# A change to a kernel

A Trainium2 kernel in raw Bass. Each change is traced through the code before it is run; then its result is given, and at the end why.

## The inputs

From the reference program:

~~~python
D_MODEL = 1024
BATCH = 1
SEQ = 512
DEPTH = 2
N_A_LAYERS = DEPTH // 2
N_B_LAYERS = DEPTH - N_A_LAYERS
PLE_DIM = 256
D_FF = 4 * D_MODEL
NORM_EPS = 1e-6
RWKV_HEAD = 64
RWKV_HEADS = D_MODEL // RWKV_HEAD
DECAY_LORA = max(32, int(round(D_MODEL ** 0.5 * 1.8 / 32)) * 32)
AAA_LORA = max(32, int(round(D_MODEL ** 0.5 * 1.8 / 32)) * 32)
GATE_LORA = max(32, int(round(0.6 * D_MODEL ** 0.8 / 32)) * 32)
GN_EPS = 64e-5
DIFF_HEAD = 64
DIFF_HEADS = D_MODEL // (2 * DIFF_HEAD)
DIFF_QK = DIFF_HEADS * 2 * DIFF_HEAD
DIFF_V = DIFF_HEADS * 2 * DIFF_HEAD
Q_BLOCK = 128
N_BUCKETS = 32
MAX_DIST = 128
kernel_name = "yoco_rwkv7_diffattn_hybrid"
_drawn_inputs = setup_inputs
def setup_inputs(seed: int = 0) -> dict:
    key = jax.random.key(seed)
    ks = iter(jax.random.split(key, 40))
    nrm = lambda shape, s: jax.random.normal(next(ks), shape, jnp.float32) * s
    uni = lambda shape, lo, hi: jax.random.uniform(next(ks), shape, jnp.float32, lo, hi)
    D, NA, NB = D_MODEL, N_A_LAYERS, N_B_LAYERS
    return {
        "x": nrm((BATCH, SEQ, D), 1.0),
        "p": nrm((DEPTH, BATCH, SEQ, PLE_DIM), 1.0),
        "norm_g": 1.0 + nrm((DEPTH, 3, D), 0.05),
        "mlp_w1": nrm((DEPTH, D, D_FF), D ** -0.5),
        "mlp_w2": nrm((DEPTH, D_FF, D), D_FF ** -0.5),
        "ple_w_up": nrm((DEPTH, PLE_DIM, D), PLE_DIM ** -0.5),
        "ple_w_gate": nrm((DEPTH, D, D), D ** -0.5),
        "rwkv_mix": uni((NA, 6, D), 0.0, 1.0),
        "rwkv_w_rkvo": nrm((NA, 4, D, D), D ** -0.5),
        "rwkv_w0": uni((NA, D), -4.0, 1.0),
        "rwkv_w1": nrm((NA, D, DECAY_LORA), D ** -0.5),
        "rwkv_w2": nrm((NA, DECAY_LORA, D), 0.5 * DECAY_LORA ** -0.5),
        "rwkv_a0": nrm((NA, D), 0.1),
        "rwkv_a1": nrm((NA, D, AAA_LORA), D ** -0.5),
        "rwkv_a2": nrm((NA, AAA_LORA, D), AAA_LORA ** -0.5),
        "rwkv_g1": nrm((NA, D, GATE_LORA), D ** -0.5),
        "rwkv_g2": nrm((NA, GATE_LORA, D), GATE_LORA ** -0.5),
        "rwkv_k_k": 0.85 + nrm((NA, D), 0.05),
        "rwkv_k_a": 1.0 + nrm((NA, D), 0.05),
        "rwkv_r_k": nrm((NA, RWKV_HEADS, RWKV_HEAD), 0.1),
        "rwkv_ln_w": 1.0 + nrm((NA, D), 0.05),
        "rwkv_ln_b": nrm((NA, D), 0.02),
        "kv_norm_g": 1.0 + nrm((D,), 0.05),
        "w_k_shared": nrm((D, DIFF_QK), D ** -0.5),
        "w_v_shared": nrm((D, DIFF_V), D ** -0.5),
        "k_norm_g": 1.0 + nrm((DIFF_HEAD,), 0.05),
        "diff_w_q": nrm((NB, D, DIFF_QK), D ** -0.5),
        "diff_q_norm_g": 1.0 + nrm((NB, DIFF_HEAD), 0.05),
        "diff_lam": nrm((NB, 4, DIFF_HEAD), 0.1),
        "diff_subln_g": 1.0 + nrm((NB, 2 * DIFF_HEAD), 0.05),
        "diff_w_o": nrm((NB, DIFF_V, D), DIFF_V ** -0.5),
        "rel_bias": nrm((N_BUCKETS, DIFF_HEADS), 0.5),
    }
def setup_inputs(seed=0):
    import zlib
    import numpy as np
    out = dict(_drawn_inputs(seed))
    spreads = {}
    factors = {'rwkv_w1': 2.931,
     'rwkv_w2': 2.918,
     'rwkv_a0': 2.71,
     'rwkv_k_k': 4.864,
     'rwkv_ln_b': 4.792,
     'kv_norm_g': 2.918,
     'k_norm_g': 5.953,
     'diff_q_norm_g': 5.622,
     'diff_lam': 7.351,
     'diff_subln_g': 3.316}
    for name, (base, spread) in spreads.items():
        noise = np.random.default_rng([zlib.crc32(name.encode()), seed]).standard_normal(out[name].shape)
        drawn = base * np.exp(spread * noise) if base else spread * noise
        out[name] = __import__('jax').numpy.asarray(drawn.astype(out[name].dtype))
    for name, factor in factors.items():
        out[name] = (out[name] * factor).astype(out[name].dtype)
    return out
~~~

## The kernel

This version passes the check below. Parts that the changes do not touch are left out, as marked.

~~~python
import math
from contextlib import ExitStack
import numpy as np
import concourse.bass as bass
from concourse import mybir
F32 = mybir.dt.float32
F32R = mybir.dt.float32r
ALU = mybir.AluOpType
ACT = mybir.ActivationFunctionType
AX = mybir.AxisListType
P = 128
D = 1024
S = 512
CT = D // P
# ... lines 15 to 17 left out
HD = 64
CH = 64
QUAD = 4
NQ = CT * S // (CH * QUAD)
BL = 32
HALF = NQ // 2
# ... lines 24 to 28 left out
(V_N00, V_N01, V_N02, V_N10, V_N11, V_N12, V_KV, V_MIX, _1, _2, _3, _4, _5,
 V_W0, V_A0, V_KK, V_KA, V_LNW, V_LNB, V_RK) = range(20)
NV = 20
MIX_R, MIX_W, MIX_K, MIX_V, MIX_A, MIX_G = range(6)
C_ID, C_BONES, C_ONES = 0, 128, 256
# ... lines 34 to 37 left out
C_DGB = C_DGA + BL
C_TRS = C_DGB + BL
C_EX2 = C_TRS + 2 * CH
C_SEG = C_EX2 + P
# ... lines 42 to 49 stand in the diff
    i = np.arange(P)
    c[:, C_ID:C_ID + P] = np.eye(P)
    c[:, C_BONES:C_BONES + P] = (i[:, None] // HD) == (i[None, :] // HD)
    c[:, C_ONES:C_ONES + P] = 1
# ... lines 54 to 61 left out
    c[:, C_TRS + CH:C_TRS + 2 * CH] = s <= t
    c[:, C_SEG:C_SEG + S] = (np.arange(S) % CH != 0)[None, :]
    c[::32, C_EX2:C_EX2 + HD] = 1
# ... lines 65 to 72 stand in the diff
            c[BUCKETS, C_HOT + x] = 1
            continue
        b = n
        if n >= BUCKETS // 2:
            b = BUCKETS // 2 + int(math.log(n / (BUCKETS // 2)) / math.log(MAX_DIST / (BUCKETS // 2)) * (BUCKETS // 2) + 1e-9)
        c[min(b, BUCKETS - 1), C_HOT + x] = 1
# ... lines 79 to 89 left out
        self.wait()
N_W1, N_A1, N_G1, N_WA2, N_K, N_R, N_V, N_G2, N_WO = 0, 1, 2, 3, 4, 8, 12, 16, 17
L_MLP = (21, 74)
# ... lines 93 to 98 stand in the diff
          diff_subln_g, diff_w_o, rel_bias, consts, out):
    bias_rows = nc.dram_tensor("bias_rows", [8, 640], F32, kind="Internal").ap()
    ctx = ExitStack()
    with ctx:
# ... lines 103 to 110 left out
        ST, HIDH, HIDL, RSTD, TMP, CST = 98816, 180736, 186880, 193024, 195072, 203264
# ... lines 112 to 121 left out
        rstd = at("rstd", RSTD, [P, S])
        tmp = at("tmp", TMP, [P, 4, S])
# ... lines 124 to 130 left out
        eps_n, eps_g, eps_0 = small[:, 84:85], small[:, 85:86], small[:, 86:87]
# ... lines 132 to 137 left out
        St = at("St", ST, [P, 5, CT, S])
        LW, R_, K_, A_, V_ = range(5)
        xtok = at("xtok", ST + 2 * 16384, [P, TT, D])
        vrows = at("vrows", ST + 3 * 16384, [NV, D])
# ... lines 142 to 151 stand in the diff
        TiT = [at(f"TiT{k}", o, [P, QUAD, CH]) for k, o in enumerate((W_HI + 4096, W_LO + 12288))]
        NB = HALF * QUAD
        inv_t = at("inv_t", W_RAW, [P, BL, BL])
# ... lines 155 to 184 left out
        pb = [ctx.enter_context(nc.psum_tensor(f"pb{i}", [P, S], F32)) for i in range(8)]
# ... lines 186 to 189 left out
        ones = cst[:, C_ONES:C_ONES + P]
# ... lines 191 to 209 left out
        s.vz, s.vb, s.z_mm, s.z_ev, s.u_mm, s.u_ev, s.grown, s.h_ev, s.y_mm, s.y_ev = (
            (sem[n + "0"], sem[n + "1"])
            for n in ("vz", "vb", "z_mm", "z_ev", "u_mm", "u_ev", "grown", "h_ev", "y_mm", "y_ev"))
        def vec(c, v):
            return PV[:, c, v:v + 1]
# ... lines 215 to 243 left out
        def _(sp):
# ... lines 245 to 247 left out
            def slot_free(n):
                sp.wait_ge(s.w_lo, n - 1)
# ... lines 250 to 266 left out
            def square(w, n0):
                with sp.Fori(0, 2) as i:
                    for h in range(2):
                        sp.wait_ge(s.w_lo, n0 + 2 * i + h - 1)
                        v = block_rows(w, 2 * i + h)
                        for q in range(2):
                            sp.dma_start(cols(wraw[:, (n0 + h) % 2, :], 256)[:, 4 * q:4 * q + 4, :],
                                         v[:, 4 * q:4 * q + 4, :]).then_inc(raw[(n0 + h) % 2], 16)
            def mlp(layer, n0):
                for half in range(2):
                    m0 = n0 + 16 * half
                    with sp.Fori(0, 4) as i:
                        for h in range(2):
                            sp.wait_ge(s.w_lo, m0 + 2 * i + h - 1)
# ... lines 281 to 285 left out
                    with sp.Fori(0, 4) as i:
                        for h in range(2):
                            sp.wait_ge(s.w_lo, m0 + 2 * i + h - 1)
# ... lines 289 to 338 left out
        def _(pool):
            for i, src in ((0, k_norm_g.rearrange("(o n) -> o n", o=1)), (1, diff_q_norm_g)):
                for h in range(2):
                    pool.dma_start(hrows[i:i + 1, h * HD:(h + 1) * HD], src).then_inc(s.hrows_in, 16)
# ... lines 343 to 347 left out
            def low(n, par, rng, first):
# ... lines 349 to 356 left out
                pool.tensor_tensor(wlo[:, par, rng], wraw[:, par, rng], whi[:, par, rng].bitcast(F32),
                                   ALU.subtract).then_inc(s.w_lo, 1)
            low(0, 0, slice(0, 1024), True)
            for k in range(CT):
# ... lines 361 to 363 left out
                pool.tensor_tensor(St[:, V_, k, :], X[:, k, 3:3 + S], X[:, k, 4:4 + S], ALU.subtract).then_inc(s.dx, 1)
# ... lines 365 to 373 left out
            link = Link(pool, s.pool_link)
            pool.wait_ge(s.pe_step, 8 * N_G2)
# ... lines 376 to 394 left out
            for k in range(2):
                pool.wait_ge(s.y_mm[k], NQ - 1)
            low(N_G2, 0, slice(0, 2048), False)
            for k in range(2):
                pool.wait_ge(s.y_mm[k], NQ)
# ... lines 400 to 423 left out
        def _(pe):
            mm = pe.matmul
            def three(o, n, w, xs, first, last):
# ... lines 427 to 429 left out
                return mm(o, wl, ah, start=False, stop=last)
            def wslice(par, c0):
                return whi[:, par, c0:c0 + P], wlo[:, par, c0:c0 + P]
# ... lines 433 to 436 left out
            for c in range(CT):
# ... lines 438 to 445 left out
                for t in range(TT):
                    ins = mm(pb[c][:, t * P:(t + 1) * P], xtok[:, t, c * P:(c + 1) * P], rstd[:, t * P:(t + 1) * P],
                             start=True, stop=True)
                ins.then_inc(s.x_tr, 1)
# ... lines 450 to 457 stand in the diff
                    if x_base is not None:
                        pe.wait_ge(s.x_ready, x_base + k + 1)
                    if hook and k in hook:
# ... lines 461 to 470 left out
            pe.wait_ge(s.w_lo, 4)
            pe.wait_ge(s.lora_rdy, 4)
            for g in range(8):
                if g == 0:
                    pe.wait_ge(s.dense_a, 2)
                elif g == 1:
# ... lines 477 to 493 left out
            def kk_spread(c):
                def f():
# ... lines 496 to 499 left out
                    mm(pb[(6, 7, 4)[c % 3]][:, :], ex2[r, :], rstd[r, :], start=True, stop=True).then_inc(s.kb_ps, 1)
                return f
            def b_score(q):
                def f():
                    c0, t = units_of(q)
# ... lines 505 to 549 left out
            def kv_turn(b):
                c, t = batch(b)
                if b:
                    pe.wait_ge(s.kv_ev, b)
# ... lines 554 to 563 left out
            def k_score(q, u):
                c0, t = units_of(q)
                if u == 0:
                    if q:
                        pe.wait_ge(s.ll_ev, q)
# ... lines 569 to 575 left out
            def b_turn(q):
                c0 = QUAD * (q // HALF)
                t = slice((q % HALF) * CH, (q % HALF + 2) * CH)
                if q:
                    pe.wait_ge(s.bt_ev, q)
                else:
                    pe.wait_ge(s.nl_raw, NQ)
# ... lines 583 to 585 left out
            def lower_times(q, u):
                hf, n0 = q // HALF, QUAD * (q % HALF)
                if u == 0:
                    pe.wait_ge(s.lo_ev, q + 1)
                    if q:
                        pe.wait_ge(s.tt_ev, q)
                    else:
                        pe.wait_ge(s.nl_raw, NQ)
# ... lines 594 to 676 left out
            def solve(x, k, i):
                if i == 0:
                    pe.wait_ge(s.z_ev[x], k + 1)
                    pe.wait_ge(s.tt_ev, k + 1)
# ... lines 681 to 686 left out
            def answer_y(x, k, i):
                if i == 0:
                    pe.wait_ge(s.u_ev[x], k + 1)
                    pe.wait_ge(s.nl_mask, k + 1)
                    pe.wait_ge(s.bt_ev, k + 1)
# ... lines 692 to 784 left out
            pe.wait_ge(s.kv_ev, NQ)
            spin(F1, 384)
            spin(F1, 384)
            answer_y(1, NQ - 1, 0)
            answer_y(1, NQ - 1, 1)
            def bonus(c):
                pe.wait_ge(s.pr_rdy, c + 1)
# ... lines 792 to 820 stand in the diff
                    pe.wait_ge(s.gn_rt, 1)
                w = (whi[:, 0, c * P:(c + 1) * P], wlo[:, 0, c * P:(c + 1) * P])
                three(pb[6 + c % 2][:, :], N_G2, w, (lora_h[:, 1, :], lora_l[:, 1, :]), True, False)
# ... lines 824 to 840 stand in the diff
                        pe.wait_ge(s.dense_v, ev0 + 2 * (b - 1))
                    dense_block(n0 + b, (n0 + b) % 2, b % 2, 2, x_base if b == 0 else None, hook if b == 0 else None)
            pe.wait_ge(s.gn_sq, CT)
            pe.wait_ge(s.x2_cp, CT)
            proj(N_WO, X_Y, 8)
            def mlp(layer, n0, x_base, ev0):
                for half in range(2):
                    e = ev0 + 24 * half
                    m0 = n0 + 16 * half
                    def two_blocks(i, first):
                        for h in range(2):
                            pe.wait_ge(s.dense_v, e + 2 * (2 * i + h) - 2)
                            dense_block(m0 + 2 * i + h, (m0 + h) % 2, h, 2, x_base if h == 0 else None,
                                        {7: lambda: norm_total(4)} if first and h == 0 and half == 0 else None)
# ... lines 855 to 865 left out
                    with pe.Fori(0, 2) as i:
                        for g in range(2):
                            pe.wait_ge(s.dense_v, e + 2 * (2 * i + g) - 2)
                            for kb in range(2):
                                n = m0 + 4 * i + 2 * g + kb
                                par = (m0 + kb) % 2
                                pe.wait_ge(s.w_lo, n + 1)
# ... lines 873 to 880 left out
            def bias_by_distance():
# ... lines 882 to 885 left out
                mm(pb[6][0:8, 0:128], relb[0:BUCKETS + 1, :], hot[0:BUCKETS + 1, S:640], start=True, stop=True).then_inc(s.bv_mm, 1)
            def ple(layer, n, x_base, ev_a, ev0):
                pe.wait_ge(s.w_lo, n + 1)
# ... lines 889 to 909 left out
            def square_total(i):
# ... lines 911 to 913 left out
                if i < 12:
                    if i >= 2:
                        pe.wait_ge(s.qk_rt, i - 1)
                    mm(pb[4 + i % 2][:, :], bones, tmp[:, i % 2, :], start=True, stop=True).then_inc(s.qk_ps, 1)
# ... lines 918 to 922 left out
            def q_spread(i):
# ... lines 924 to 926 left out
                r = slice(32 * (i - 12), 32 * (i - 12) + 32)
                mm(pb[7 - i % 2][:, :], ex2[r, :], rstd[r, :], start=True, stop=True).then_inc(s.q_ps, 1)
            def qk_total(i0):
                def f():
                    square_total(i0)
                    square_total(i0 + 1)
                return f
# ... lines 934 to 940 left out
                            ins = pe.transpose(pb[6 + i % 2][:, t * P:(t + 1) * P], tmp[:, 2 + i % 2, t * P:(t + 1) * P], ident)
                        ins.then_inc(s.v_tr, 1)
                return f
# ... lines 944 to 950 stand in the diff
            for b in range(4):
                pe.wait_ge(s.dense_v, 88 + 2 * (b - 1))
                dense_block(N_Q + b, b % 2, b % 2, 2, X_Q if b == 0 else None, {5: qk_total(8 + 2 * b - 2)} if b else {5: v_turn(6)})
            def scores(i):
# ... lines 955 to 960 left out
                for cmp in range(2):
                    r = slice(HD * cmp, HD * cmp + HD)
                    mm(pb[2 * (i % 2) + cmp][:, 0:w], QT[r, h, b * P:(b + 1) * P], KT[r, h, 0:w],
# ... lines 964 to 971 left out
            def head_total(h):
                pe.wait_ge(s.o_sq, h + 1)
                mm(pb[7][0:8, :], one_col[:, 8 - h:16 - h], tmp[:, h % 2, :], start=(h == 0), stop=(h == 7)).then_inc(s.o_ps, 1)
# ... lines 975 to 1019 left out
            for c in range(CT):
                pe.wait_ge(s.upd, 8 + c + 1)
# ... lines 1022 to 1027 left out
        def _(act):
# ... lines 1029 to 1038 left out
            def high(n, par, rng=slice(0, 2048), first=False):
                act.wait_ge(raw[par], 16 * (n - par) + 32)
                if not first:
                    act.wait_ge(s.pe_step, 8 * (n - 1))
                A(whi[:, par, rng], wraw[:, par, rng], ACT.Copy).then_inc(s.w_hi, 1)
            def split_high(k, src, gain, free):
# ... lines 1045 to 1048 left out
                else:
                    A(xh[:, k, :], src, ACT.Copy, scale=gain).then_inc(s.x_hi, 1)
            def norm_root(i):
                act.wait_ge(s.norm_ps, i)
                A(rstd[:, :], pb[4][:, :], ACT.Sqrt, bias=eps_n, scale=1.0 / D).then_inc(s.norm_rt, 1)
# ... lines 1054 to 1061 left out
            A(x_rms, x_ss, ACT.Sqrt, bias=eps_n, scale=1.0 / D).then_inc(s.x_rt, 1)
            high(0, 0, slice(0, 1024), True)
            act.wait_ge(s.par_ev, 1)
            for c in range(CT):
                act.wait_ge(s.x_tr, c + 1)
                A(X[:, c, 4:4 + S], pb[c][:, :], ACT.Copy, scale=vec(c, V_N00)).then_inc(s.h_ready, 1)
# ... lines 1068 to 1080 left out
            A(rstd[0:64, :], pb[0][0:64, :], ACT.Tanh).then_inc(s.dense_a, 1)
# ... lines 1082 to 1084 left out
            A(rstd[64:128, :], pb[2][64:128, :], ACT.Copy).then_inc(s.dense_a, 1)
# ... lines 1086 to 1097 left out
            A(lora_h[96:128, 2, :], St[96:128, K_, 1, :], ACT.Copy).then_inc(s.lora_hi, 1)
            high(4, 0)
            for g in range(8):
                act.wait_ge(s.pe_step, 24 + g + 1)
                for m in range(2):
                    c = (2 * g + m) % 8
                    kind, bias = (LW, V_W0) if g < 4 else (A_, V_A0)
# ... lines 1105 to 1108 left out
            def decay_before(c):
                act.wait_ge(s.g_cum, 2 * c + 2)
                A(St[:, LW, c, :], (prep_a, prep_b)[c % 2][:, :], ACT.Exp, scale=-KAPPA).then_inc(s.dec, 1)
            def kk_square(c):
# ... lines 1113 to 1115 left out
                A(tmp[:, c % 2, :], St[:, K_, c, :], ACT.Square, scale=vec(c, V_KK)).then_inc(s.kk_sq, 1)
            def kk_root(i):
# ... lines 1118 to 1120 left out
                A(rstd[:, :], pb[4 + i][:, :], ACT.Sqrt, bias=eps_0).then_inc(s.kk_rt, 1)
            def decays(c):
# ... lines 1123 to 1126 left out
                A((prep_a, prep_b)[c % 2][:, :], St[:, R_, c, :], ACT.Exp, scale=KAPPA).then_inc(s.exps, 1)
                A(gC[:, c * 8:(c + 1) * 8], St[:, R_, c, CH - 1:S:CH], ACT.Exp, scale=-KAPPA).then_inc(s.exps, 1)
                act.wait_ge(s.exps, 3 * c + 2)
                A(St[:, R_, c, :], St[:, R_, c, :], ACT.Exp, scale=-KAPPA).then_inc(s.exps, 1)
# ... lines 1131 to 1134 left out
            for t in range(12):
# ... lines 1136 to 1148 left out
                if t < 4 or t >= 8:
                    kind, c = (K_, 2 * t) if t < 4 else (V_, 2 * (t - 8))
                    act.wait_ge(s.pe_step, 8 * (n + 1))
                    for m in range(2):
                        A(St[:, kind, c + m, :], pb[2 * (1 - t % 2) + m][:, :], ACT.Copy).then_inc(s.dense_a, 1)
# ... lines 1154 to 1177 left out
            def kv_taken(b):
# ... lines 1179 to 1190 left out
                ins.then_inc(s.kv_ev, 1)
            def b_taken(q):
                if q < HALF:
# ... lines 1194 to 1197 left out
                    A(b_rows(q, 1), b_turned(q, 1), ACT.Copy).then_inc(s.bt_ev, 1)
            def lower_taken(q):
                if q < HALF:
# ... lines 1201 to 1203 left out
                    A(Xc[:, :, 0:BL], pb[FI][:, 0:P].rearrange("p (u t) -> p u t", t=BL), ACT.Copy, scale=odd).then_inc(s.xb_ev, 1)
            def corner_taken(q):
                if q < HALF:
# ... lines 1207 to 1209 left out
                    A(TiT[q % 2][:, :, BL:CH], pb[FI][:, P:2 * P].rearrange("p (u t) -> p u t", t=BL), ACT.Copy)\
                        .then_inc(s.tt_ev, 1)
# ... lines 1212 to 1219 left out
            def take_u(x, k):
# ... lines 1221 to 1223 left out
                A(flat(Us[x]), pb[ZU[x]][:, P:2 * P], ACT.Copy).then_inc(s.u_ev[x], 1)
            def take_y(x, k):
# ... lines 1226 to 1229 left out
                A(St[:, LW, c:c + 2, units_of(k)[1]],
                  pb[HY[x]][:, 0:2 * P].rearrange("p (i t) -> p i t", t=P)[:, :, CH:P], ACT.Copy).then_inc(s.y_ev[x], 1)
            def square(c):
                if c == 0:
# ... lines 1234 to 1242 stand in the diff
            for q in range(HALF + 2, NQ):
                raw_scores(q)
            kv_taken(0)
# ... lines 1246 to 1249 left out
            for k in range(NQ):
# ... lines 1251 to 1261 left out
                if k == NQ - 1:
                    for x in range(2):
                        act.wait_ge(s.y_mm[x], NQ - 1)
                    high(N_G2, 0)
# ... lines 1266 to 1280 stand in the diff
            def square(c, slot, src_sem, src_count):
# ... lines 1282 to 1289 stand in the diff
                    split_high(k, X[:, k, 0:S], vec(k, gain), free)
            def proj(n0, ev0, gain):
                for b in range(4):
                    if n0 == N_WO or b:
                        high(n0 + b + 1, (n0 + b + 1) % 2)
# ... lines 1295 to 1298 left out
                    for m in range(2):
                        square(2 * b + m, m, s.dense_v, ev0 + 2 * b + m + 1)
            def mlp(layer, n0, ev0, ni, gain):
                for half in range(2):
                    m0 = n0 + 16 * half
                    h0 = 32 * layer + 16 * half
                    def two_blocks(i, first):
                        for h in range(2):
                            high(m0 + 2 * i + h + 1, (m0 + h + 1) % 2)
# ... lines 1308 to 1325 left out
                    else:
                        for b in range(8):
# ... lines 1328 to 1332 left out
                            if b % 2:
                                for m in range(2):
                                    square(b - 1 + m, m, s.dense_v, ev0 + 40 + b + m)
            def ple(layer, n, ni):
                high(n + 1, (n + 1) % 2)
                if layer == 0:
                    act.wait_ge(s.pe_step, 8 * n)
                    act.dma_start(hot[:, :], consts[:, C_HOT:C_HOT + 640]).then_inc(s.hot_in, 16)
# ... lines 1341 to 1345 left out
                high(n + 2, n % 2)
                for b in range(4):
                    if layer == 0 and b == 3:
                        splits(V_KV, 8 * (n + 4), 0, 6)
                    for m in range(2):
# ... lines 1351 to 1364 stand in the diff
            act.wait_ge(s.upd, 8)
            def head_square(i):
                src = KT[:, i, :] if i < 8 else q_raw(i)
# ... lines 1368 to 1372 left out
                A(tmp[:, i % 2, :], src, ACT.Square).then_inc(s.qk_sq, 1)
            def head_root(i):
                act.wait_ge(s.qk_ps, i + 1)
                A(tmp[:, i % 2, :], pb[4 + i % 2][:, :], ACT.Sqrt, bias=eps_n, scale=1.0 / HD).then_inc(s.qk_rt, 1)
# ... lines 1377 to 1422 left out
            def head_take(h):
# ... lines 1424 to 1427 left out
                if h >= 6:
                    act.wait_ge(s.o_ps, h - 1)
                    act.wait_ge(s.o_sq, h)
                    A(tmp[:, h % 2, :], pb[5 + h % 2][:, :], ACT.Square).then_inc(s.o_sq, 1)
            act.wait_ge(s.qk_ps, 16)
            A(rstd[:, :], pb[6][:, :], ACT.Sqrt, bias=eps_n, scale=1.0 / HD).then_inc(s.qk_rt, 1)
            high(N_DO + 1, 1)
            for i in range(1, 32 + 4):
                if i - 1 < 32:
                    exps(i - 1)
                if 0 <= i - 3 < 32:
                    attn_copy(i - 3)
                if i >= 8 and i % 4 == 0:
                    head_take((i - 8) // 4)
            head_take(7)
            act.wait_ge(s.o_ps, 8)
            act.wait_ge(s.rows_0, 2)
            A(rstd[0:8, :], pb[7][0:8, :], ACT.Sqrt, bias=eps_n[0:8, :], scale=1.0 / P).then_inc(s.o_rt, 1)
            act.wait_ge(s.pe_step, 8 * N_DO)
            for h in range(8):
                act.wait_ge(s.o_f, h + 1)
                split_high(h, tmp[:, 2 + h % 2, :], None, None)
            proj(N_DO, 96, V_N11)
# ... lines 1451 to 1457 left out
        def _(dve):
            link = Link(dve, s.vec_link)
            tt, stt, ts = dve.tensor_tensor, dve.scalar_tensor_tensor, dve.tensor_scalar
            dve.memset(eps_n, NORM_EPS).then_inc(s.vec_link, 1)
            dve.memset(eps_g, GN_EPS).then_inc(s.vec_link, 1)
            link.n = 2
# ... lines 1464 to 1469 left out
            dve.reciprocal(x_rms, x_rms).then_inc(s.x_rs, 1)
            dve.wait_ge(s.x_rs, 1)
            dve.wait_ge(s.cst_in, 16)
            for t in range(TT):
                ts(rstd[:, t * P:(t + 1) * P], ident, x_rms[:, t:t + 1], None, ALU.mult).then_inc(s.x_dg, 1)
# ... lines 1475 to 1503 left out
            def lora_low(dst, high, src, r):
                z = slice(64, 128) if r == slice(0, 64) else slice(0, r.start)
                tt(dst[r], src[r], high[r].bitcast(F32), ALU.subtract).then_inc(s.lora_rdy, 1)
                if z.stop:
                    ts(dst[z], src[z], 0.0, None, ALU.mult).then_inc(s.lora_rdy, 1)
# ... lines 1509 to 1525 left out
            def log_decays(c):
                if c == 0:
                    dve.wait_ge(s.cst2_in, 16)
                    dve.wait_ge(s.lora_rdy, 7)
# ... lines 1530 to 1536 left out
                tt((prep_a, prep_b)[c % 2][:, :], St[:, R_, c, :], St[:, LW, c, :], ALU.subtract).then_inc(s.g_cum, 1)
            def kk_invert(i):
                dve.wait_ge(s.kk_rt, i + 1)
                link(ts(rstd[:, :], rstd[:, :], 1e-12, None, ALU.max))
                dve.reciprocal(rstd[:, :], rstd[:, :]).then_inc(s.kk_rs, 1)
            def prep(c):
# ... lines 1543 to 1552 left out
                stt(kn, k, vec(c, V_KK), pb[(6, 7, 4)[c % 3]][:, :], ALU.mult, ALU.mult).then_inc(s.kn, 1)
# ... lines 1554 to 1556 left out
                link.wait()
# ... lines 1558 to 1562 left out
            def r_tiles(b):
                dve.wait_ge(s.pe_step, 8 * (N_R + b + 1))
                for m in range(2):
                    c = 2 * b + m
                    dve.wait_ge(s.exps, 3 * c + 3)
                    tt(St[:, R_, c, :], St[:, R_, c, :], pb[2 * (1 - b % 2) + m][:, :], ALU.mult).then_inc(s.dense_v, 1)
# ... lines 1569 to 1587 left out
            dve.wait_ge(s.vec_link, link.n)
            lk = Link(dve, s.inv_lk)
            def block_pieces(hf, i):
                if i == 0:
                    dve.wait_ge(s.nl_raw, HALF * (hf + 1))
                    if hf == 0:
                        dve.wait_ge(s.w_lo, N_V + 3)
# ... lines 1595 to 1629 left out
            def local_scores(q):
# ... lines 1631 to 1636 left out
                tt(KV[q % 4][:, :, :].rearrange("p u (b t) -> p u b t", t=CH)[:, :, 0:3:2, :],
                   pb[F2][:, :].rearrange("p (u b t) -> p u b t", b=2, t=CH), tri.rearrange("p u (b t) -> p u b t", t=CH), ALU.mult)\
                    .then_inc(s.ll_ev, 1)
# ... lines 1640 to 1644 left out
            def corner_taken(q):
                if HALF <= q < NQ:
                    dve.wait_ge(s.t5_mm, q + 1)
                    dve.wait_ge(s.u_mm[1], q - 1)
                    dve.tensor_copy(TiT[q % 2][:, :, BL:CH], pb[FI][:, P:2 * P].rearrange("p (u t) -> p u t", t=BL))\
                        .then_inc(s.tt_ev, 1)
            def b_taken(q):
                if HALF <= q < NQ:
# ... lines 1653 to 1655 left out
                    dve.tensor_copy(b_rows(q, 1), b_turned(q, 1)).then_inc(s.bt_ev, 1)
# ... lines 1657 to 1670 left out
            def bonus_product(c):
                if c == 0:
                    dve.wait_ge(s.kv_mm, NQ)
                if c >= 2:
                    dve.wait_ge(s.bon_ps, c - 1)
                stt(tmp[:, 2 + c % 2, :], St[:, R_, c, :], vec(c, V_RK), St[:, K_, c, :], ALU.mult, ALU.mult)\
                    .then_inc(s.pr_rdy, 1)
            def bonus_sum(c):
# ... lines 1679 to 1681 left out
                if c == 0:
                    dve.wait_ge(s.kv_mm, NQ)
                tt(St[:, V_, c, :], St[:, V_, c, :], pb[4 + c % 2][:, :], ALU.mult).then_inc(s.bon_v, 1)
# ... lines 1685 to 1687 left out
            dve.wait_ge(s.w_lo, N_V + 4)
# ... lines 1689 to 1697 left out
            for k in range(NQ):
# ... lines 1699 to 1713 left out
                    inverse_late(4 * k - 1)
                corner_taken(k + 1)
                if k == NQ - 1:
# ... lines 1717 to 1726 stand in the diff
            for c in range(CT):
                t = tmp[:, c % 2, :]
# ... lines 1729 to 1735 stand in the diff
                    dve.wait_ge(s.x_hi, X_Y + c - 1)
                    dve.wait_ge(s.x_ready, X_Y + c - 1)
                tt(tmp[:, 2 + c % 2, :], t, pb[6 + c % 2][:, :], ALU.mult).then_inc(s.y_fin, 1)
# ... lines 1739 to 1742 left out
            squares = [0]
            def clear_acc(i):
                if i > 1:
                    dve.wait_ge(s.norm_ps, i - 1)
                link(dve.memset(tmp[:, 3, :], 0.0))
            def add_square(slot):
                i = squares[0]
# ... lines 1750 to 1756 stand in the diff
            def splits(gain, base, k0=0, k1=CT):
                for k in range(k0, k1):
                    dve.wait_ge(s.x_hi, base + k + 1)
                    stt(xl[:, k, :], X[:, k, 0:S], vec(k, gain), xh[:, k, :].bitcast(F32), ALU.mult, ALU.subtract)\
                        .then_inc(s.x_ready, 1)
            def proj(n0, i, gain, base):
                dve.wait_ge(s.x_ready, (X_Y if i == 1 else X_O) + CT)
                clear_acc(i)
                for b in range(4):
# ... lines 1766 to 1768 left out
                    for m in range(2):
                        residual(2 * b + m, pb[2 * (b % 2) + m][:, :], old=St[:, K_, 2 * b + m, :] if i == 1 else None)
                    if b == 3:
                        splits(gain, base, 6)
                    for m in range(2):
                        add_square(m)
            def mlp(layer, n0, ev0, gain, base):
                for half in range(2):
# ... lines 1777 to 1779 left out
                    with dve.Fori(0, 4) as i:
                        for h in range(2):
                            done = 4 * i + 2 * h
                            dve.wait_ge(s.pe_step, 8 * (m0 + 2 * i + h + 1))
                            for m in range(2):
                                tt(tmp[:, m, :], pb[2 * h + m][:, :], rstd[:, :], ALU.mult).then_inc(s.dense_v, 1)
# ... lines 1786 to 1813 left out
            def ple(layer, n, ni):
# ... lines 1815 to 1819 left out
                for b in range(4):
# ... lines 1821 to 1826 left out
                    for m in range(2):
                        tt(tmp[:, m, :], pb[2 * (b % 2) + m][:, :], rstd[:, :], ALU.mult).then_inc(s.dense_v, 1)
                    for m in range(2):
# ... lines 1830 to 1832 left out
                        link(tt(tmp[:, m, :], tmp[:, m, :], UP[:, c, :], ALU.mult))
                        residual(c, tmp[:, m, :], s.upd)
                        if layer == 0 and b < 3:
# ... lines 1836 to 1843 stand in the diff
            norm_finish(1)
            mlp(0, L_MLP[0], 16, V_N02, X_P0)
            ple(0, L_MLP[0] + 32, 2)
            norm_finish(3)
            def head_norm(i):
                dve.wait_ge(s.qk_rt, i + 1)
                dve.reciprocal(tmp[:, i % 2, :], tmp[:, i % 2, :]).then_inc(s.qk_rs, 1)
                dve.wait_ge(s.qk_rs, i + 1)
                if i < 8:
                    stt(KT[:, i, :], KT[:, i, :], qk_gain, tmp[:, i % 2, :], ALU.mult, ALU.mult).then_inc(s.qk_n, 1)
# ... lines 1854 to 1858 left out
            def times_rstd(n, b, dsts, sem=s.dense_v):
                dve.wait_ge(s.pe_step, 8 * (n + 1))
                for m in range(2):
                    tt(dsts[m], pb[2 * (b % 2) + m][:, :], rstd[:, :], ALU.mult).then_inc(sem, 1)
# ... lines 1863 to 1867 left out
            for b in range(4):
# ... lines 1869 to 1874 left out
                for m in range(2):
                    tt(tmp[:, 2 + m, :], pb[2 * (b % 2) + m][:, :], rstd[:, :], ALU.mult).then_inc(s.dense_v, 1)
# ... lines 1877 to 1886 left out
            def logits(i):
# ... lines 1888 to 1890 left out
                bias = strip[:, h, 0:w]
                bias = bass.AP(bias.tensor, bias.offset + w - 1, [bias.ap[0], [-1, w]])
                for m in range(2):
                    k = 2 * (i % 3) + m
                    dve.wait_ge(s.s_mm, 2 * i + m + 1)
                    dve.tensor_tensor_reduce(out=Lg[i % 3][:, m, 0:w], in0=pb[2 * (i % 2) + m][:, 0:w], in1=bias,
                                             scale=-1.0, scalar=3.0e38, op0=ALU.add, op1=ALU.min,
# ... lines 1898 to 1906 left out
            def invert_sums(i):
                k = 2 * (i % 3)
                dve.wait_ge(s.pexp, 2 * i + 2)
                dve.reciprocal(st_r[:, k:k + 2], st_l[:, k:k + 2]).then_inc(s.rec, 1)
            dve.wait_ge(s.pe_step, 8 * N_DO)
            dve.wait_ge(s.dense_v, 96)
            for i in range(32 + 2):
# ... lines 1914 to 1917 left out
                if i == 3:
                    dve.wait_ge(s.qk_rt, 13)
                    dve.reciprocal(rstd[:, :], rstd[:, :]).then_inc(s.qk_rs, 1)
# ... lines 1921 to 1923 left out
                if i == 10:
                    dve.memset(rstd[:, :], 0.0).then_inc(s.rows_0, 1)
# ... lines 1926 to 1928 left out
            dve.reciprocal(rstd[0:8, :], rstd[0:8, :]).then_inc(s.o_rs, 1)
            for h in range(8):
# ... lines 1931 to 1935 left out
                stt(tmp[:, 2 + h % 2, :], QT[:, h, :], subg, pb[4 + h % 4][:, :], ALU.mult, ALU.mult).then_inc(s.o_f, 1)
# ... lines 1937 to 1962 left out
~~~

## The check

Each version is built for the chip and then run in the instruction-level simulator with its race detector on. The run must end, and the outputs must be finite and agree with the reference within bounds. A version can fail by a data race, a semaphore race, a deadlock, NaN or inf, wrong values, a read of memory that it has not written, or a refusal by the build. The simulator fills memory that was never written with NaN and refuses most reads of bytes that still belong to an earlier tile. The race detector takes semaphore waits and drains, with what follows from them, as order. Queue order serves between TensorE's matmuls and transposes, except in the row-tile case below; on another engine it does not order a compute instruction's write after an earlier compute instruction's read, whatever the distance. It also counts as data races, when nothing orders them, two engines on one PSUM bank and 32-partition quadrant, reads included; two matmuls from different row tiles of one tiling mode into one bank and quadrant; and two Pool instructions in which different Q7 cores both read or both write the same 16 partitions, the cores being counted from each operand's start partition. A wait on an engine's compute instruction covers its earlier compute instructions. Most reads of SBUF or PSUM bytes last written under another tensor's name are refused, padding included.

## Change 1, to the kernel above

~~~diff
--- before.py
+++ after.py
@@ -42,8 +42,8 @@
 C_END = C_SEG + S
 C_CEN = C_END
 C_SEL = C_CEN + P
-C_EXP = C_SEL + 32
-C_HOT = C_EXP + D
+C_EXP = C_SEL + 48
+C_HOT = C_EXP + 2 * P
 C_ALL = C_HOT + 640
 def shape_constants():
     c = np.zeros((P, C_ALL), np.float32)
@@ -65,8 +65,8 @@
     c[16::32, C_EX2 + HD:C_EX2 + P] = 1
     c[:, C_CEN:C_CEN + P] = np.eye(P) - ((i[:, None] // HD) == (i[None, :] // HD)) / HD
     c[i, C_SEL + 14 + i // HD] = 1
-    for h in range(D // HD):
-        c[h, C_EXP + h * HD:C_EXP + (h + 1) * HD] = 1
+    for h in range(4):
+        c[h::32, C_EXP + h * HD:C_EXP + (h + 1) * HD] = 1
     for x in range(640):
         n = x - (P - 1)
         if n < 0:
@@ -93,6 +93,9 @@
 N_KS, N_VS, N_Q, N_DO = 58, 62, 66, 70
 N_ALL = 111
 X_W, X_A, X_G, X_K, X_R, X_V, X_Y, X_M0, X_P0, X_KV, X_Q, X_O, X_M1, X_P1 = (8 * i for i in range(14))
+PE_SUMS = 22
+def added(i):
+    return i if i <= PE_SUMS else max(PE_SUMS, i - 2)
 def trunk(nc, x, p, norm_g, mlp_w1, mlp_w2, ple_w_up, ple_w_gate, rwkv_mix, rwkv_w_rkvo, rwkv_w0, rwkv_w1,
           rwkv_w2, rwkv_a0, rwkv_a1, rwkv_a2, rwkv_g1, rwkv_g2, rwkv_k_k, rwkv_k_a, rwkv_r_k, rwkv_ln_w,
           rwkv_ln_b, kv_norm_g, w_k_shared, w_v_shared, k_norm_g, diff_w_q, diff_q_norm_g, diff_lam,
@@ -142,10 +145,12 @@
         hrows = at("hrows", ST + 3 * 16384 + 4096, [3, P])
         xtok2 = at("xtok2", XX, [P, TT, D])
         gn_c = at("gn_c", ST + 3 * 16384, [P, C_HOT - C_CEN])
-        head_sel, head_exp = gn_c[:, P:P + 32], gn_c[:, P + 32:]
+        head_sel, head_exp = gn_c[:, P:P + 48], gn_c[:, P + 48:]
         centre = at("centre", CST + 4 * C_END + 4 * CT * NV + 896, [P, P])
         prep_a = at("prep_a", HIDH, [P, S])
         prep_b = at("prep_b", HIDL, [P, S])
+        y_square = (tmp[:, 0, :], tmp[:, 1, :], prep_a[:, :], prep_b[:, :])
+        RB_BANK = (0, 1, 4, 5, 2, 3, 4, 5)
         W3 = 3 * CH
         W3 = 3 * CH
         KV = [at(f"KV{k}", o, [P, QUAD, 4 * CH]) for k, o in enumerate((W_HI, W_LO + 8192, W_HI + 5120, W_LO + 13312))]
@@ -450,8 +455,17 @@
             norms = [0]
             def norm_total(bank):
                 norms[0] += 1
-                pe.wait_ge(s.acc, 8 * norms[0])
+                pe.wait_ge(s.acc, added(8 * norms[0]))
                 mm(pb[bank][:, :], ones, tmp[:, 3, :], start=True, stop=True).then_inc(s.norm_ps, 1)
+            def shared_total_six():
+                norms[0] += 1
+                pe.wait_ge(s.acc, PE_SUMS)
+                mm(pb[4][:, :], ones, tmp[:, 3, :], start=True, stop=False)
+            def shared_total_two():
+                for m in range(2):
+                    pe.wait_ge(s.sq_rdy, PE_SUMS + m + 1)
+                    ins = mm(pb[4][:, :], ones, tmp[:, m, :], start=False, stop=m == 1)
+                ins.then_inc(s.norm_ps, 1)
             def dense_block(n, par, pair, width=2, x_base=None, hook=None, rows=None):
                 pe.wait_ge(s.w_lo, n + 1)
                 for k in range(CT):
@@ -792,29 +806,15 @@
                 if c >= 2:
                     pe.wait_ge(s.bon_v, c - 1)
                 mm(pb[4 + c % 2][:, :], bones, tmp[:, 2 + c % 2, :], start=True, stop=True).then_inc(s.bon_ps, 1)
-            def variance(c):
-                pe.wait_ge(s.gn_sq, c + 1)
-                if c == 0:
+            def variances(g):
+                pe.wait_ge(s.gn_sq, 4 * g + 4)
+                if g == 0:
                     pe.wait_ge(s.gnc_in, 16)
-                mm(pb[7][0:16, :], head_sel[:, 14 - 2 * c:30 - 2 * c], tmp[:, c % 2, :], start=(c == 0), stop=(c == CT - 1))\
-                    .then_inc(s.gn_ps, 1)
-            for x in range(2):
-                pe.wait_ge(s.u_ev[x], NQ)
-                pe.wait_ge(s.y_ev[x], NQ)
-            pe.wait_ge(s.kv_ev, NQ)
-            pe.wait_ge(s.ll_ev, NQ)
-            pe.wait_ge(s.bt_ev, NQ)
-            pe.wait_ge(s.tt_ev, NQ)
-            for c in range(CT + 1):
-                if c < CT:
-                    bonus(c)
-                if c:
-                    variance(c - 1)
-            pe.wait_ge(s.gn_sq, CT)
-            pe.wait_ge(s.bon_v, CT)
-            pe.wait_ge(s.w_lo, N_G2 + 1)
-            pe.wait_ge(s.lora_rdy, 7)
-            for c in range(CT):
+                for q in range(4):
+                    ins = mm(pb[7][32 * q:32 * q + 32, :], head_sel[:, 14 - 2 * g:46 - 2 * g], y_square[q],
+                             start=(g == 0), stop=(g == 1))
+                ins.then_inc(s.gn_ps, 1)
+            def gate(c):
                 if c >= 2:
                     pe.wait_ge(s.y_fin, c - 1)
                 if c == 1:
@@ -824,17 +824,53 @@
                 w = (whi[:, 0, 1024 + c * P:1024 + (c + 1) * P], wlo[:, 0, 1024 + c * P:1024 + (c + 1) * P])
                 three(pb[6 + c % 2][:, :], N_G2, w, (lora_h[:, 2, :], lora_l[:, 2, :]), False, True)\
                     .then_inc(s.pe_step, 1)
-                pe.wait_ge(s.x2_in, 64)
+            def x_turn(c):
                 if c >= 2:
                     pe.wait_ge(s.x2_cp, c - 1)
-                else:
-                    pe.wait_ge(s.bon_v, CT)
                 for t in range(TT):
                     ins = pe.transpose(pb[2 + c % 2][:, t * P:(t + 1) * P], xtok2[:, t, c * P:(c + 1) * P], ident)
                 ins.then_inc(s.x2_tr, 1)
-                pe.wait_ge(s.gn_rs, 1)
-                mm(pb[4 + c % 2][:, :], head_exp[:, c * P:(c + 1) * P], rstd[:, :], start=True, stop=True)\
-                    .then_inc(s.rb_ps, 1)
+            def rstd_rows(c0):
+                for c in (c0, c0 + 1):
+                    q, g = c % 4, c // 4
+                    r = slice(32 * q, 32 * q + 32)
+                    mm(pb[RB_BANK[c]][:, :], head_exp[r, g * P:(g + 1) * P], rstd[r, :], start=True, stop=True)\
+                        .then_inc(s.rb_ps, 1)
+            for x in range(2):
+                pe.wait_ge(s.u_ev[x], NQ)
+                pe.wait_ge(s.y_ev[x], NQ)
+            pe.wait_ge(s.kv_ev, NQ)
+            pe.wait_ge(s.ll_ev, NQ)
+            pe.wait_ge(s.bt_ev, NQ)
+            pe.wait_ge(s.tt_ev, NQ)
+            for c in range(CT):
+                bonus(c)
+                if c == 3:
+                    variances(0)
+            variances(1)
+            pe.wait_ge(s.gn_sq, CT)
+            pe.wait_ge(s.w_lo, N_G2 + 1)
+            pe.wait_ge(s.lora_rdy, 7)
+            pe.wait_ge(s.x2_in, 64)
+            gate(0)
+            x_turn(0)
+            x_turn(1)
+            gate(1)
+            for c in range(2, 6):
+                x_turn(c)
+            pe.wait_ge(s.gn_rs, 1)
+            rstd_rows(0)
+            x_turn(6)
+            x_turn(7)
+            pe.wait_ge(s.bon_v, CT)
+            rstd_rows(2)
+            for c in range(2, CT):
+                gate(c)
+                if c == 2:
+                    pe.wait_ge(s.x2_cp, CT)
+                    rstd_rows(4)
+                if c == 5:
+                    rstd_rows(6)
             def proj(n0, x_base, ev0, hook=None):
                 for b in range(4):
                     if b >= 2:
@@ -944,7 +980,7 @@
             for b in range(4):
                 pe.wait_ge(s.dense_v, 72 + 2 * (b - 1))
                 dense_block(N_KS + b, b % 2, b % 2, 2, X_KV if b == 0 else None,
-                            {5: qk_total(2 * b - 2)} if b else {7: lambda: norm_total(4)})
+                            {5: qk_total(2 * b - 2)} if b else {6: shared_total_six, 7: shared_total_two})
             for b in range(4):
                 pe.wait_ge(s.dense_v, 80 + 2 * (b - 1))
                 dense_block(N_VS + b, b % 2, b % 2, 2, None, {5: v_turn(2 * b - 2)} if b else {5: qk_total(6)})
@@ -1234,9 +1270,9 @@
                     for x in range(2):
                         act.wait_ge(s.y_ev[x], NQ)
                     A(small[0:1, 180:181], small[0:1, 84:85], ACT.Sqrt)
-                if c >= 2:
-                    act.wait_ge(s.gn_ps, c - 1)
-                A(tmp[:, c % 2, :], St[:, LW, c, :], ACT.Square).then_inc(s.gn_sq, 1)
+                if c >= 4:
+                    act.wait_ge(s.gn_ps, 1)
+                A(y_square[c % 4], St[:, LW, c, :], ACT.Square).then_inc(s.gn_sq, 1)
             act.wait_ge(s.pe_step, 8 * N_G2)
             raw_scores(HALF)
             raw_scores(HALF + 1)
@@ -1266,15 +1302,15 @@
             take_y(1, NQ - 1)
             for c in range(CT):
                 square(c)
-                if c == 0:
+                if c == 3:
                     high(N_WO, 1)
-            act.wait_ge(s.gn_ps, CT)
-            act.wait_ge(s.rows_0, 1)
-            A(rstd[0:16, :], pb[7][0:16, :], ACT.Sqrt, bias=eps_g[0:16, :], scale=1.0 / HD).then_inc(s.gn_rt, 1)
-            act.wait_ge(s.pr_rdy, CT)
+            act.wait_ge(s.gn_ps, 2)
+            A(rstd[:, :], pb[7][:, :], ACT.Sqrt, bias=eps_g, scale=1.0 / HD).then_inc(s.gn_rt, 1)
             for c in range(CT):
+                act.wait_ge(s.pr_rdy, c + 1)
                 act.wait_ge(s.x2_tr, c + 1)
                 A(St[:, K_, c, :], pb[2 + c % 2][:, :], ACT.Copy).then_inc(s.x2_cp, 1)
+            for c in range(CT):
                 act.wait_ge(s.y_fin, c + 1)
                 split_high(c, tmp[:, 2 + c % 2, :], None, None)
             squares = [0]
@@ -1282,8 +1318,8 @@
                 i = squares[0]
                 squares[0] += 1
                 act.wait_ge(src_sem, src_count)
-                if i >= 2:
-                    act.wait_ge(s.acc, i if slot == 2 else i - 1)
+                if i >= 2 and i not in (PE_SUMS, PE_SUMS + 1):
+                    act.wait_ge(s.acc, added(i) if slot == 2 else added(i - 1))
                 A(tmp[:, slot, :], X[:, c, 0:S], ACT.Square).then_inc(s.sq_rdy, 1)
             def splits(gain, free, k0=0, k1=CT):
                 for k in range(k0, k1):
@@ -1351,14 +1387,14 @@
                         c = 2 * b + m
                         act.wait_ge(s.dense_v, 64 + 88 * layer + c + 1)
                         A(tmp[:, m, :], tmp[:, m, :], ACT.Sigmoid).then_inc(s.sig, 1)
+                    if n + 3 + b < N_ALL:
+                        high(n + 3 + b, (n + 1 + b) % 2)
                     if layer == 0 and b == 3:
                         act.wait_ge(s.upd, 8)
                         splits(V_KV, 8 * (n + 4), 6)
-                    if n + 3 + b < N_ALL:
-                        high(n + 3 + b, (n + 1 + b) % 2)
                     if layer == 0:
                         for m in range(2):
-                            square(2 * b + m, 2, s.upd, 2 * b + m + 1)
+                            square(2 * b + m, m if b == 3 else 2, s.upd, 2 * b + m + 1)
             proj(N_WO, 8, V_N01)
             mlp(0, L_MLP[0], 16, 1, V_N02)
             ple(0, L_MLP[0] + 32, 2)
@@ -1717,10 +1753,10 @@
                     bonus_product(0)
             for c in range(CT):
                 bonus_sum(c)
-            dve.memset(rstd[:, :], 0.0).then_inc(s.rows_0, 1)
-            dve.wait_ge(s.gn_rt, 1)
+                if c == 5:
+                    dve.wait_ge(s.gn_rt, 1)
+                    dve.reciprocal(rstd[:, :], rstd[:, :]).then_inc(s.gn_rs, 1)
             dve.wait_ge(s.vec_link, link.n)
-            dve.reciprocal(rstd[0:16, :], rstd[0:16, :]).then_inc(s.gn_rs, 1)
             for x in range(2):
                 dve.wait_ge(s.y_ev[x], NQ)
             dve.wait_ge(s.bon_v, CT)
@@ -1729,7 +1765,7 @@
                 dve.wait_ge(s.rb_ps, c + 1)
                 if c >= 2:
                     dve.wait_ge(s.y_fin, c - 1)
-                link(stt(t, St[:, LW, c, :], vec(c, V_LNW), pb[4 + c % 2][:, :], ALU.mult, ALU.mult))
+                link(stt(t, St[:, LW, c, :], vec(c, V_LNW), pb[RB_BANK[c]][:, :], ALU.mult, ALU.mult))
                 link(stt(t, t, vec(c, V_LNB), St[:, V_, c, :], ALU.add, ALU.add))
                 dve.wait_ge(s.pe_step, 8 * N_G2 + c + 1)
                 if c >= 2:
@@ -1750,7 +1786,7 @@
                 squares[0] += 1
                 dve.wait_ge(s.sq_rdy, i + 1)
                 if i:
-                    dve.wait_ge(s.acc, i)
+                    dve.wait_ge(s.acc, added(i))
                 tt(tmp[:, 3, :], tmp[:, 3, :], tmp[:, slot, :], ALU.add).then_inc(s.acc, 1)
             def residual(c, b, sem=s.dense_v, old=None):
                 tt(X[:, c, 0:S], X[:, c, 0:S] if old is None else old, b, ALU.add).then_inc(sem, 1)
@@ -1836,8 +1872,7 @@
                             add_square(2)
                     if layer == 0 and b == 3:
                         splits(V_KV, X_KV, 6)
-                        add_square(2)
-                        add_square(2)
+                        squares[0] += 2
                     dve.wait_ge(s.upd, 8 * layer + 2 * b + 2)
             dve.wait_ge(s.x2_cp, 8)
             proj(N_WO, 1, V_N01, X_M0)
~~~

### Trace

1. Hunks in order.
- Constants: `C_SEL` is 48 wide and `C_EXP` is 2*P wide with ones at rows `h::32`.
- `PE_SUMS = 22` and `added(i)` are new.
- `gn_c` slices change; `y_square` (tmp 0, tmp 1, prep_a, prep_b) and `RB_BANK` are new.
- PE: `norm_total` uses `added`; `shared_total_six` and `shared_total_two` use bank 4, `acc`, `sq_rdy` and `norm_ps`.
- PE: `variances(g)` replaces `variance(c)` in bank 7. `gate`, `x_turn` and `rstd_rows` are split out and reordered.
- N_KS hooks move to keys 6 and 7.
- ACT: `square(c)` writes `y_square`; the sqrt covers all of `rstd`, and its `rows_0` wait goes; `pr_rdy` is awaited per c; the copies and the splits are separate loops.
- ACT: `square` waits use `added`; in `ple`, `high` moves ahead of `splits`, and b == 3 squares go to tmp m.
- DVE: the `memset(rstd)` with its `rows_0` increment is deleted; the reciprocal moves into the `bonus_sum` loop at c == 5; `RB_BANK` is read; `added` is used; two `add_square` calls are dropped.

2. Head selection. The ones in `head_sel` stand in columns 14 and 15. For g=0 the slice is 14:46, so the hot outputs are 0 and 1; for g=1 it is 12:44, so they are 2 and 3. Both fit in 48 columns. Output rows are 32q+2g+{0,1} for c=4g+q. The other rows receive zero, so all 128 rows of bank 7 are written. `gn_c` is 128+48+256 = 432 wide, matching C_HOT-C_CEN.

3. Expansion. `head_exp[32q:32q+32, g*P:(g+1)*P]` has ones at row h and columns h*64, so g=0 takes h=0,1 and g=1 takes h=2,3. This agrees with step 2. Unused rows hold 1/sqrt(eps_g), finite, against zeros. The values are sound.

4. Do the four column outputs in bank 7 clear each other? The PSUM page of the Trainium skill gives the zero region as bank × quadrants written. Each q owns a quadrant, and each has start at g=0. They do not.

5. Row-tiled `rstd_rows`: c=2 and c=6 share bank 4 with q=2 both times, and c=3 and c=7 share bank 5 with q=3. `rstd_rows(6)` follows `gate(5)`, which waited y_fin 4, so c=0..3 have been read. `rstd_rows(4)` into banks 2 and 3 follows x2_cp 8. `rstd_rows(2)` into 4 and 5 follows bon_v 8. `rstd_rows(0)` uses banks 0 and 1 after the scan's eviction waits. Projection block 0 follows `gate(7)`, which waited y_fin 6, so banks 0 and 1 are free by then.

6. Copies into `St[:, K_, c, :]`: ACT waits pr_rdy c+1, which is incremented by the product that reads the same c. `bonus_product(0)` waits kv_mm NQ, covering PE's reads. The per-c wait suffices.

7. `y_square` reuse: c=4..7 wait gn_ps 1, incremented after PE's four reads of g=0. PE waits gn_sq 4 and 8. The two-group exchange does not cycle by itself.

8. Does the c == 5 wait on gn_rt cycle? gn_rt needs gn_ps 2, hence `variances(1)`, which stands after `bonus(7)`. `bonus(7)` waits bon_v 6, met by sums 0..5, and pr_rdy 8, which needs `bonus_product(7)`. Only `bonus_product(0)` stands before the loop; where products 1..7 are issued lies in left-out lines next to `bonus_sum`. If each sum issues only the next product, product 7 sits in sum 6, behind the wait, and the cycle closes. The printed lines do not settle this.

9. Third norm. Squares are i=16..23. i=22 and 23 skip the acc wait and write tmp 0 and 1 after upd 7 and 8, when the residual has read those slots. PE waits acc 22 for the running sum, then sq_rdy 23 and 24. It issues start, middle and stop in bank 4, and one norm_ps increment follows. Next norm: i=24 in DVE waits added(24)=22, and PE waits added(32)=30, equal to 22+8. The counts agree.

10. `high` moved before `splits` at b == 3 with n=53: `high(59, 1)` waits pe_step 8*58, and block 57 has run because ACT has already taken its sigmoid. No cycle there.

11. The deleted `memset`. What else depended on its `rows_0` increment? The printed increments in the old code are `dve.memset(rstd[:, :], 0.0).then_inc(s.rows_0, 1)` after the bonus sums, and the same form at `if i == 10` in the attention loop. The waits were `rows_0, 1` before the group-norm sqrt and `act.wait_ge(s.rows_0, 2)` before `A(rstd[0:8, :], pb[7][0:8, :], ACT.Sqrt, ...)`.

12. After the change the first increment is gone and so is the first wait. The second wait still stands in the unchanged ACT code with value 2. The only printed increment left is the one at i == 10, so `rows_0` ends at 1. An extra increment hidden in left-out lines would have to exist already. The old wait of 1 paired with the first memset and the wait of 2 with the second, so none is expected.

13. Consequence. ACT stops after `head_take(7)` at rows_0 >= 2 with the value 1. o_rt is never incremented, so DVE cannot invert the head roots, o_f never rises, PE gets no splits for N_DO, and the output is never finished. This holds on every schedule.

14. Ranking. The dropped increment leaves an unmet wait for certain. The c == 5 ordering of step 8 may stop the run even earlier, also as a hang. The new bank and buffer uses are closed by their waits, and no arithmetic fault appeared. The forecast is that the run stops in a deadlock.

Verdict before the run: it deadlocks (chance of passing: 3 in 100).

### Result

The version deadlocked.

~~~text
DeadlockException: Deadlock detected!
simulate(): machine quiescent with 10 timeline(s) still parked — deadlock:
  Core 0: ACT waits for PE, PE waits for DVE, DVE waits for ACT.
  The program has branches, so an instruction said to be still to come may never run.
  Core 0: ACT is stuck at I-9480 (Activation, kernel.py:1308): gn_ps (Sem200) is 1 and must be >= 2. PE I-4378 (Matmult, kernel.py:814) would add 1, but comes 5 instructions after I-4372, where PE is stuck.
  Core 0: PE is stuck at I-4372 (EventSemaphore, just before kernel.py:808): pr_rdy (Sem205) is 7 and must be >= 8. DVE I-11742 (TensorScalarPtr, kernel.py:1712) would add 1, but comes 1 instruction after I-11740, where DVE is stuck.
  Core 0: DVE is stuck at I-11740 (Reciprocal, kernel.py:1758): gn_rt (Sem201) is 0 and must be >= 1. ACT I-9480 (Activation, kernel.py:1308) would add 1, but ACT is stuck at it.
  Core 0: SP is stuck at I-13197 (FusedRegOps, just before kernel.py:278): w_lo (Sem104) is 18 and must be >= 19. PL I-1080 (TensorTensor, kernel.py:362) would add 1, but comes 2 instructions after I-13273, where PL is stuck; 14 more instructions would add to it.
  Core 0: PL is stuck at I-13273 (FusedRegO
~~~

## Trying a fix

The message closes the cycle that step 8 left open. ACT's root at line 1308 has gn_ps 1 of 2; PE, before `variances(1)`, has pr_rdy 7 of 8; DVE's reciprocal has gn_rt 0 of 1. The missing product comes one instruction after that reciprocal, so it is likely issued at the start of `bonus_sum(6)`. The line `if c == 5:` set this off. The reciprocal has to follow product 7; `c == 6` supplies that and still precedes the last sum. SP and PL also stand; PL's text is cut. Steps 11 to 13 name a second fault, not reached here: `rows_0` now has one printed increment, so the wait for 2 must become a wait for 1.

~~~diff
--- before.py
+++ after.py
@@ -1478,5 +1478,5 @@
             head_take(7)
             act.wait_ge(s.o_ps, 8)
-            act.wait_ge(s.rows_0, 2)
+            act.wait_ge(s.rows_0, 1)
             A(rstd[0:8, :], pb[7][0:8, :], ACT.Sqrt, bias=eps_n[0:8, :], scale=1.0 / P).then_inc(s.o_rt, 1)
             act.wait_ge(s.pe_step, 8 * N_DO)
@@ -1754,5 +1754,5 @@
             for c in range(CT):
                 bonus_sum(c)
-                if c == 5:
+                if c == 6:
                     dve.wait_ge(s.gn_rt, 1)
                     dve.reciprocal(rstd[:, :], rstd[:, :]).then_inc(s.gn_rs, 1)
~~~

Sum 6 needs only `bonus(6)`; with product 7 issued and `bon_v` past 6, PE can run `bonus(7)` and `variances(1)`, and ACT can raise `gn_rt`. Sum 7 needs nothing behind the reciprocal. The later `rows_0` wait now matches the memset at `i == 10`. The remaining risk is a race hidden by this stop: the early `x_turn` and `gate(0)` no longer wait for `bon_v` 8, and the scan's use of `prep_a` and `prep_b` is left out. Chance of passing: 77 in 100.

The patched version passed the check.

The run confirms that the cycle is gone and that the later `rows_0` wait is met; the patched version was not run on a chip. It cures both faults and adds no wait. The reciprocal gives up its place ahead of sum 6 but still precedes sum 7. Placing it after sum 7, as before the change, would give up that overlap too. The try guessed at left-out lines in placing product 7 at the start of `bonus_sum(6)`. Neither hunk was run alone.

## Why change 1 failed

The deciding rule comes from the code and the message: engine streams that issue in order deadlock when each waits for an increment that stands behind another's wait. Before the change the wait for `gn_rt` stood after the whole `bonus_sum` loop, behind every product. A chip would hang too, since the Trainium skill's page on debugging hangs names unsatisfiable semaphore waits as a cause.

The second fault has its own rule: an absolute wait counts every earlier increment, so deleting one lowers what later waits can reach.

The trace in hindsight. The forecast was right. The trace rested mainly on another cause: steps 11 to 14 chose `rows_0`, while the reported cycle was only the open doubt of step 8, which leaned on left-out lines. The message supplied the position of product 7.

Step 13 is false for this run in "ACT stops after `head_take(7)` at rows_0 >= 2 with the value 1". ACT stopped far earlier, at the group-norm root. The `rows_0` shortage is real by the printed code, but no run reached it uncorrected; the patched version has the wait at 1.

To carry over. When a wait is moved ahead of instructions whose increments another engine needs, in a loop or not, follow that wait back through each engine's issue order and check that no needed increment stands behind it. When an incrementing instruction is deleted, recount every later absolute wait on its semaphore.
